# A change to a kernel

A Trainium2 kernel in raw Bass. Each change is traced through the code before it is run; then its result is given, and at the end why.

## The inputs

From the reference program:

~~~python
D_MODEL = 1024
BATCH = 1
SEQ = 512
DEPTH = 2
DEC_BATCH = 8
DEC_SEQ = 1
PAST_LEN = 1024
PAGE_SIZE = 128
DN_HEADS = 4
DN_DK = 128
DN_DV = 128
DN_CONV = 4
DN_CHUNK = 64
DA_HEADS = 4
DA_DH = 64
DA_DV = 2 * DA_DH
FFN_DIM = ((8 * D_MODEL // 3 + 127) // 128) * 128
PLE_DIM = 256
Q_BLOCK = 128
RMS_EPS = 1e-6
DN_QK = DN_HEADS * DN_DK
DN_V = DN_HEADS * DN_DV
DN_CONV_CH = 2 * DN_QK + DN_V
DA_QK = DA_HEADS * 2 * DA_DH
DA_V = DA_HEADS * DA_DV
IN_WIDTHS = (DN_CONV_CH, DN_V, DN_HEADS, DN_HEADS, DA_QK, DA_QK, DA_V, D_MODEL, D_MODEL)
D_IN = DN_CONV_CH + DN_V + 2 * DN_HEADS + 2 * DA_QK + DA_V + 2 * D_MODEL
kernel_name = "hybrid_deltanet_diffattn_macaron_step"
~~~

The reference program's inputs, by name, type and shape:

~~~text
x_prompt: float32 [1, 512, 1024]
x_sample: float32 [8, 1, 1024]
cache_k: float32 [2, 80, 128, 4, 128]
cache_v: float32 [2, 80, 128, 4, 128]
state_delta: float32 [2, 8, 4, 128, 128]
state_conv: float32 [2, 8, 3, 1536]
page_table: int32 [8, 8]
p_prompt: float32 [2, 1, 512, 256]
p_sample: float32 [2, 8, 1, 256]
norm_ffn1: float32 [2, 1024]
ffn1_w1: float32 [2, 1024, 2816]
ffn1_w3: float32 [2, 1024, 2816]
ffn1_w2: float32 [2, 2816, 1024]
norm_mix: float32 [2, 1024]
w_in: float32 [2, 1024, 5640]
dn_conv_w: float32 [2, 4, 1536]
dn_a_log: float32 [2, 4]
dn_dt_bias: float32 [2, 4]
dn_norm: float32 [2, 128]
da_lambda_q1: float32 [2, 64]
da_lambda_k1: float32 [2, 64]
da_lambda_q2: float32 [2, 64]
da_lambda_k2: float32 [2, 64]
da_norm: float32 [2, 128]
w_a: float32 [2, 512, 1024]
w_b: float32 [2, 512, 1024]
w_o: float32 [2, 1024, 1024]
norm_ffn2: float32 [2, 1024]
ffn2_w1: float32 [2, 1024, 2816]
ffn2_w3: float32 [2, 1024, 2816]
ffn2_w2: float32 [2, 2816, 1024]
norm_ple: float32 [2, 1024]
w_ple_gate: float32 [2, 1024, 1024]
w_ple: float32 [2, 256, 1024]
norm_final: float32 [1024]
~~~

## The kernel

This version passes the check below. Parts that the changes do not touch are left out, as marked.

~~~python
import math
from contextlib import ExitStack
import numpy as np
import concourse.bass as bass
from concourse import mybir
ALU = mybir.AluOpType
ACT = mybir.ActivationFunctionType
AXX = mybir.AxisListType.X
F32 = mybir.dt.float32
R32 = mybir.dt.float32r
I32 = mybir.dt.int32
P = 128
D = 1024
KD = D // P
# ... lines 15 to 18 left out
DEPTH = 2
H = 4
FF = 2816
KF = FF // P
GE = 10
# ... lines 24 to 42 left out
G_GAIN, G_CONV, G_VEC, G_LAM = 0, 76, 172, 174 + 4 * NV
NG = G_LAM + 8 * HD
CH = 64
# ... lines 46 to 107 left out
        self.sem, self.steps, self.iters, self.bias, self.count = sem, steps, iters, bias, 0
# ... lines 109 to 118 left out
def hybrid_trunk(nc, A, O):
    ctx = ExitStack()
    with ctx:
# ... lines 122 to 135 left out
        X = sb("X", [P, KD, T])
# ... lines 137 to 140 left out
        R = sb("R", [P, T])
        par = sb("par", [P, G_LAM])
        gains, convw, bcast = par[:, G_GAIN:G_CONV], par[:, G_CONV:G_VEC], par[:, G_VEC:G_LAM]
# ... lines 144 to 149 left out
        UHa, ULa = (at(n, [P, 4, 512], R32, ring_at + 8192 * k) for k, n in enumerate(("UHa", "ULa")))
        UHb, ULb = (at(n, [P, 3, 512], R32, ring_at + 16384 + 6144 * k) for k, n in enumerate(("UHb", "ULb")))
# ... lines 152 to 175 left out
        Gh = sb("Gh", [P, KF, T], R32)
        gl_at = top.at
        Gl = sb("Gl", [P, KF, T], R32)
# ... lines 179 to 181 left out
        XR = at("XR", [P, 6, 4, HT], R32, g_at + GE * T * 4)
# ... lines 183 to 185 left out
        XT = [at(f"XT{i}", [P, 2, 4, HT], R32, o) for i, o in enumerate(xt_at)]
        PWh, PWl = ([at(f"{n}{i}", [P, 4, 512], R32, o + k * 8192) for i, o in enumerate(pw_at)] for k, n in enumerate(("PWh", "PWl")))
        SS = [at(f"SS{i}", [P, 4, HT], F32, o) for i, o in enumerate((g_at + 4 * T * 4, g_at + 6 * T * 4, gl_at + 20 * T * 4))]
# ... lines 189 to 244 left out
        S, Sd, vn = hr.sb("S", [P, 2, H, P]), hr.sb("Sd", [P, H, P]), hr.sb("vn", [P, 2, 2 * P])
# ... lines 246 to 248 left out
        Lx, Lb = (at(n, [P, SEQ], F32, tmp_at + 2048 * m) for m, n in enumerate(("Lx", "Lb")))
        Zx, Eb = (at(n, [P, SEQ], F32, tb_at + 2048 * m) for m, n in enumerate(("Zx", "Eb")))
        Es = at("Es", [P, PAST], F32, tmp_at)
        Osb = at("Osb", [P, SEQ], F32, tmp_at + T * 4)
        bias = [at(f"bias{n}", [P, SEQ], F32, o) for n, o in enumerate((h_at + 2 * T * 4, tmp_at))]
# ... lines 254 to 259 left out
        kb = [at(f"kb{n}", [P, 4, SEQ], F32, o) for n, o in enumerate((ring_at, ring_at + 8192, ring_at + 16384, ring_at + 24576))]
# ... lines 261 to 273 left out
        yT = yr.sb("yT", [P, KD, T])
        ps = ctx.enter_context(nc.psum_tensor("ps", [P, 8, 512], F32))
# ... lines 276 to 278 left out
        def sem(name):
            return ctx.enter_context(nc.semaphore(name))
        NE = 102
        NH = 32
        NHS = 16
        FREE = 2
# ... lines 285 to 290 left out
        evac = sem("evac")
        hh_ready = sem("hh_ready")
        h_ready = sem("h_ready")
        ple_half, pg_ready, sg_ready, x_ready6 = (sem(n) for n in ("ple_half", "pg_ready", "sg_ready", "x_ready6"))
        sq_ready = sem("sq_ready")
        acc_ready = sem("acc_ready")
# ... lines 297 to 301 left out
        g_ready, gh_done, gv_done = sem("g_ready"), sem("gh_done"), sem("gv_done")
# ... lines 303 to 310 left out
        def pair(b):
            return ps[:, b:b + 2, 0:HT]
        def halves(t):
            return t.rearrange("p (a c) -> p a c", a=2)
        def track(name, steps, iters=1, bias=0):
            return Track(sem(name), steps.split(), iters, bias)
        levels = range(1, LV)
        PAGES_HELD = [s * NPAGE + h * 4 + g for h in range(2) for s in range(NSEQ) if h or s > 3 for g in range(4)]
        EARLY = {9: (0,), 10: (1,), 12: (2,), 13: (3,), 15: (4, 5)}
        VALUES = (1, 1, 1, 2, 1, 0, 1, 2, 1, 0, 1, 2, 0, 0, 0, 1, 1, 1)
        loads, late_loads, par_load, w_load, warm_ready = (
            sem(n) for n in ("loads", "late_loads", "par_load", "w_load", "warm_ready"))
        x_load = [sem(f"x_load{n}") for n in range(4)]
        start_dve, start_act = sem("start_dve"), sem("start_act")
        y_ready = sem("y_ready")
        half_product, half_evac2, half_gate, half_x, half_sq, half_sum, half_root, half_rec, half_r, half_ones = (
            sem(n) for n in ("half_product", "half_evac2", "half_gate", "half_x", "half_sq", "half_sum", "half_root", "half_rec", "half_r", "half_ones"))
        cv_ready = sem("cv_ready")
        cv_done = sem("cv_done")
        cm_load, ba_load, sc_load = sem("cm_load"), sem("ba_load"), sem("sc_load")
        tail_out, s_out, kv_out = (sem(n) for n in ("tail_out", "s_out", "kv_out"))
        st_out = [sem("st_out0"), sem("st_out1")]
        st_load, p_load = [sem("st_load0"), sem("st_load1")], sem("p_load")
        k_load = [sem(f"k_load{n}") for n in range(4)]
        t_pe = track("t_pe", "ba tok gcum sab")
        t_dve = track("t_dve", "csam ba bt ax g kdx sexp sab")
        t_act = track("t_act", "csam w beta softplus decays asam")
        l_act = track("l_act", "sq0 sq1 rt0 rt1", 4)
        l_pe = track("l_pe", "sum0 sum1", 4)
# ... lines 340 to 353 left out
        q_pe = track("q_pe", "k0 k1 own " + " ".join(f"k{j}" for j in range(2, 16)) + " p " + " ".join(f"v{j}" for j in range(16)) + " so")
        q_dve = track("q_dve", "qz own k0 max c pz o")
# ... lines 356 to 371 left out
        g_dve = track("g_dve", "m0 l0 m1 l1 m2 l2 m3 l3")
# ... lines 373 to 405 left out
        def _(sp_):
# ... lines 407 to 418 left out
            def ffn(L, nb, up, down, hid):
                for n in range(0 if L or hid else 1, KF):
                    if n == 1:
                        sp_.wait_ge(block_done, L * NB + nb + FREE)
# ... lines 423 to 426 left out
                for n in range(2 * KD):
# ... lines 428 to 433 left out
                    if hid and n == 1:
                        sp_.wait_ge(split_done, L * NB + nb + KF + FREE)
# ... lines 436 to 446 left out
            def x_in(n):
                sp_.dma_start(X[:, 2 * n:2 * n + 2, :], A["x"][:, 2 * n:2 * n + 2, :]).then_inc(x_load[n], 16)
# ... lines 449 to 459 left out
            for L in range(DEPTH):
                ffn(L, 0, A["ffn1_up"], A["ffn1_down"], 0)
                seq(L, B_IN, B_IN + 2)
                sp_.wait_ge(evac, L * NE + (FREE + 30))
# ... lines 464 to 477 left out
                sp_.wait_ge(evac, L * NE + 42 + FREE)
                sp_.dma_start(O["kv"][L], U[:, U_K:U_K + 2 * H, :]).then_inc(kv_out, 16)
                sp_.wait_ge(block_done, L * NB + (B_GATE - 1 + FREE))
                for t in range(2):
                    cache_pages(sp_, A["cache_k"], L, t, known)
                sp_.wait_ge(split_done, L * NB + (B_GATE - 1 + FREE))
                state_load(L, 1)
                sp_.wait_ge(block_done, L * NB + (B_GATE + FREE))
# ... lines 486 to 507 left out
                load(L, B_GATE + 1, 1, A["w_gate"][L, 1])
                sp_.wait_ge(a_pe.sem, a_pe.at("out3", L))
                for n in range(2, 8):
                    load(L, B_GATE + n, n % 2, A["w_gate"][L, n])
                for n in range(4):
                    load(L, B_GATE + 8 + n, n % 2, A["w_ab"][L, n])
                for n in range(4):
                    load(L, B_O + n, n % 2, A["w_o"][L, n])
                ffn(L, B_UP2, A["ffn2_up"], A["ffn2_down"], 1)
                for n in range(2):
                    load(L, B_PLE + n, n, A["w_ple"][L, n], cols=1024)
                for n in range(4):
                    load(L, B_PLE + 2 + n, n % 2, A["w_ple_gate"][L, n])
            for n, (m0, m1) in enumerate(((0, 2), (2, 4), (4, 6), (6, 7), (7, 8))):
                sp_.wait_ge(y_ready, m1)
                sp_.dma_start(O["y"][:, m0:m1, :], yT[:, m0:m1, :]).then_inc(outs, 16)
            sp_.wait_ge(outs, 16 * 5)
            sp_.wait_ge(tail_out, DEPTH * 32)
            sp_.wait_ge(s_out, DEPTH * 32)
            sp_.wait_ge(kv_out, DEPTH * 16)
            for b in range(2):
                sp_.wait_ge(st_out[b], DEPTH * 16)
        def eq(x):
            return x.unsqueeze(2).broadcast_to([x.shape[0], x.shape[1], P])
        def heads(x):
            return x.unsqueeze(1).broadcast_to([P, H, P])
        def bank4(b):
            return ps[:, b, :].rearrange("p (h c) -> p h c", h=H)
# ... lines 536 to 556 left out
        def _(pe):
            def product(slot, cols, ks, ms, rh, rl, bank, starts=True, stops=True, before=None, k0=0, at=0, done=block_done):
                for k in range(ks):
                    if before:
                        before(k)
                    for m in range(ms):
                        o = at + k * cols + m * P
                        h, l = whi[:, slot, o:o + P], wlo[:, slot, o:o + P]
                        for n, (w, x) in enumerate(((h, rh), (h, rl), (l, rh))):
                            for c in range(2):
                                last = nc.tensor.matmul(ps[:, bank + 2 * m + c, 0:HT], w,
                                                        x[:, k0 + k, c * HT:(c + 1) * HT],
                                                        start=starts and k == 0 and n == 0,
                                                        stop=stops and k == ks - 1 and n == 2)
                last.then_inc(done, 1)
            def split_ready(L, n):
                pe.wait_ge(split_done, L * NB + n + (FREE + 1))
            def banks_ready(L, u):
                pe.wait_ge(evac, L * NE + u + 1)
            def h_wait(L, nj):
                def wait(k):
                    pe.wait_ge(h_ready, L * NHS + (FREE + KD * (nj // 2) + k + 1))
                    if k == KD - 1:
                        norm_sum(L, nj)
                return wait
            def block8(L, n, u, p, nj, k=KD, rh=Hh, rl=Hl, before=None, k0=0):
                split_ready(L, n)
# ... lines 584 to 586 left out
                product(p, 256, k, 2, rh, rl, 4 * p, before=before, k0=k0)
            def block_low(L, n, u, i, mid=None):
                split_ready(L, n)
                for m in range(2):
# ... lines 591 to 595 left out
                    elif i:
                        pe.wait_ge(evac, L * NE + u + FREE)
                    for k in range(KD):
# ... lines 599 to 602 left out
                        for t, (w, x) in enumerate(((h, Hh), (h, Hl), (l, Hh))):
# ... lines 604 to 609 left out
            def norm_sum(L, nj):
                if L == 0 and nj == 0:
                    pe.wait_ge(loads, 16)
                pe.wait_ge(acc_ready, L * NH + KD * (nj + 1))
# ... lines 614 to 622 left out
            def first_pair(L, n, u, nj):
                block8(L, n, u, 0, nj, before=h_wait(L, nj))
# ... lines 625 to 630 left out
            def up_waits(L, nb, ub, hid, n, f):
                g, s = up_first(L, hid), formed(L, hid, 0)
                if f == 0:
                    pe.wait_ge(up_lo, 2 * n + (2 * g + 1))
                    pe.wait_ge(evac, L * NE + n + (ub + 1))
# ... lines 636 to 638 left out
                elif f == 4:
                    pe.wait_ge(split_done, n + (L * NB + nb + FREE + 1))
# ... lines 641 to 643 left out
            def up_product(p, f):
                for i in range(4):
                    w = slice(i * P, (i + 1) * P)
                    for t, (a, x) in enumerate(((WH[f], XH[f]), (WH[f], XL[f]), (WL[f], XH[f]))):
# ... lines 648 to 651 left out
            def up_block(L, nb, ub, hid, n, p, before=None):
                for f in range(7):
                    up_waits(L, nb, ub, hid, n, f)
                    if before and f == 1:
                        before()
                    up_product(p, f)
            def up_plain(L, nb, ub, hid, n, h, l, before=None):
                p = n % 2
                pe.wait_ge(up_lo, 2 * n + (2 * up_first(L, hid) + 2))
                pe.wait_ge(evac, L * NE + n + (ub + 1))
                for k in range(KD):
                    i, odd = divmod(k, 2)
                    if k == (0 if n else 1):
                        pe.wait_ge(split_done, n + (L * NB + nb + FREE + 1))
# ... lines 666 to 670 left out
                    if before:
                        before(k)
# ... lines 673 to 681 left out
            def ffn(L, nb, ub, nj, hid):
# ... lines 683 to 689 left out
                    if k == (1 if L else 3):
                        norm_sum(L, nj)
                up_plain(L, nb, ub, hid, 0, PWh[hid], PWl[hid], raw_part)
                if np == 1:
                    norm_sum(L, nj)
                for n in range(1, np):
                    up_plain(L, nb, ub, hid, n, *((UHa, ULa) if n % 2 else (PWh[hid], PWl[hid])), late_norm if n == 1 else None)
                up_block(L, nb, ub, hid, np, 1, all_forms)
                with pe.Fori((np + 1) // 2, KF // 2) as i:
                    for p in range(2):
                        up_block(L, nb, ub, hid, 2 * i + p, p)
                low = x * KF
                def eleventh(k):
                    if k == GE:
                        pe.wait_ge(gv_done, low + GE + 1)
                for q in range(2):
                    for hf in range(2):
                        for j in range(4):
                            split_ready(L, nb + KF + 8 * q + 4 * hf + j)
                            if hf == 0:
                                pe.wait_ge(evac, L * NE + FREE + ub + (KF + j + 1 if q else KF - 1 + j // 2))
                            if q or hf:
                                pe.wait_ge(gv_done, low + KF)
                            else:
                                pe.wait_ge(gv_done, low + GE)
                            product(j % 2, P, 11, 1, Gh, Gl, 2 * j, starts=hf == 0, stops=hf == 1, k0=11 * hf,
                                    before=eleventh if q + hf + j == 0 else None)
            def tr(out, in_, rows=P):
                return nc.tensor.transpose(out, in_, CC[0:rows, C_ID:C_ID + rows])
            def turned(b, where, in_, rows=P):
                out = ps[part(b), where[0], where[1]]
                return nc.tensor.matmul(out, in_, CC[0:rows, C_ID:C_ID + rows], start=True, stop=True)
            pe.wait_ge(warm_ready, 1)
            for n in range(7):
                nc.tensor.matmul(ps[:, 7, 0:HT], warm[:, 0:P], warm[:, :], start=True, stop=True)
            for L in range(DEPTH):
                ffn(L, 0, 0, 0, 0)
                first_pair(L, 38, 30, 1)
                with pe.Fori(1, 3) as i:
# ... lines 729 to 743 left out
                pe.wait_ge(evac, L * NE + (37 + FREE))
                for k in range(KD // 4):
                    for c in range(2):
                        for g in range(4):
                            last = nc.tensor.matmul(ps[32 * g:32 * g + 32, 4 + c, 0:HT], wbg[:, 4 * k + g, :],
                                                    X[:, 4 * k + g, c * HT:(c + 1) * HT], start=k == 0, stop=k == KD // 4 - 1)
# ... lines 750 to 825 left out
                def invert_first(G):
                    pe.wait_ge(d_pool.sem, d_pool.at(f"m0{G}", L))
# ... lines 828 to 890 left out
                def key(t):
                    s, half = t % NSEQ, t // NSEQ
                    cache_ready(pe, L, t)
                    if s == 0 and half:
                        pe.wait_ge(q_dve.sem, q_dve.at("k0", L))
# ... lines 896 to 1066 left out
                for i in range(NI + 2):
                    if i < NI:
                        att_scores(*divmod(i, 4))
                    if i >= 6 and i % 4 == 2:
                        att_out((i - 6) // 4)
                    if i > 1:
                        att_tr(*divmod(i - 2, 4))
# ... lines 1074 to 1108 left out
                pe.wait_ge(evac, L * NE + (52 + FREE))
                for t, (i, j) in enumerate(AB):
                    n = B_GATE + 8 + i
                    if j == 0:
                        split_ready(L, n)
# ... lines 1114 to 1116 left out
                    product(n % 2, 256, 4, 2, Yh, Yl, 4 * (t % 2), k0=4 * j, at=1024 * j, done=block_done if j else a_done)
                for i in range(4):
                    block8(L, B_O + i, 60 + i, i % 2, None, rh=Mh, rl=Ml,
                           before=(lambda k: pe.wait_ge(g_dve.sem, g_dve.at(f"l{k // 2}", L))) if i == 0 else None)
# ... lines 1121 to 1123 left out
                for i in range(4):
                    if i % 2 == 0:
                        split_ready(L, B_PLE + i // 2)
                    banks_ready(L, 94 + i)
                    product(i // 2, 512, 2, 2, PTh, PTl, 4 * (i % 2), at=256 * (i % 2), done=block_done if i % 2 else a_done)
# ... lines 1129 to 1132 left out
                for i in range(4):
                    split_ready(L, B_PLE + 2 + i)
# ... lines 1135 to 1137 left out
                    if i < 3:
                        product(i % 2, 256, KD, 2, Hh, Hl, 4 * (i % 2), before=None if i else ple_sum)
                    else:
                        product(1, 256, KD, 1, Hh, Hl, 4, done=ple_half)
                        if L + 1 < DEPTH:
                            product(1, 256, KD, 1, Hh, Hl, 6, at=P)
            for c in range(2):
                for k in range(KD):
                    o = k * 256 + P
                    h, l = whi[:, 1, o:o + P], wlo[:, 1, o:o + P]
                    for n, (w, x) in enumerate(((h, Hh), (h, Hl), (l, Hh))):
                        last = nc.tensor.matmul(ps[:, 6 + c, 0:HT], w, x[:, k, c * HT:(c + 1) * HT],
                                                start=k == 0 and n == 0, stop=k == KD - 1 and n == 2)
                last.then_inc(half_product, 1)
# ... lines 1152 to 1159 left out
            pe.wait_ge(half_ones, 1)
            pe.wait_ge(acc_ready, DEPTH * NH + KD - 2)
            for c in range(2):
                token_sums(accu, c, True, False)
            pe.wait_ge(sq_ready, DEPTH * NH + KD - 1)
            for c in range(2):
                token_sums(ta[:, 0, :], c, False, False)
            for c in range(2):
                pe.wait_ge(half_sq, c + 1)
                token_sums(ta[:, 1, :], c, False, True).then_inc(half_sum, 1)
            pe.wait_ge(half_rec, 1)
            pe.wait_ge(half_evac2, 2)
            n4 = HT - 2 * P
            for c in range(2):
                for q in range(2):
                    nc.tensor.matmul(ps[:, 6 + c, q * P:(q + 1) * P], R[:, 2 * c + q:2 * c + q + 1].broadcast_to([P, P]), ident,
                                     start=True, stop=True)
                last = nc.tensor.matmul(ps[:, 6 + c, 2 * P:HT], R[0:n4, 4 + c:5 + c].broadcast_to([n4, P]), CC[0:n4, C_ID:C_ID + n4],
                                        start=True, stop=True)
            last.then_inc(half_r, 1)
        def split_chunk_act(act, L, nj, m, par, ready):
# ... lines 1181 to 1183 left out
            nc.scalar.activation(col(Hh, m), Xc(m), ACT.Copy, scale=gain(L, nj, m)).then_inc(hh_ready, 1)
        def split_chunk_dve(dve, L, nj, m, par):
            dve.drain()
            dve.wait_ge(sq_ready, L * NH + KD * nj + m + 1)
            nc.vector.tensor_tensor(acc[:, :], acc[:, :], ta[:, par, :], ALU.add).then_inc(acc_ready, 1)
# ... lines 1189 to 1193 left out
        def Xc(m):
            return col(X, m)
        def at_s(x, s):
            return x[:, :, bass.ds(s, 1)].rearrange("p h o -> p (h o)")
        def gain(L, nj, m):
            return gains[:, bass.ds((L * NORMS + nj) * KD + m, 1)]
        def raw_act(act, L, nj, hid, m):
            i = m // 2
            if m % 2:
                nx = nc.scalar.activation(XR[:, 1:3, i, :], halves(X[:, m, :]), ACT.Copy, scale=gain(L, nj, m))
            else:
                nc.scalar.activation(XT[hid][:, 0, i, :], X[:, m, 0:HT], ACT.Copy, scale=gain(L, nj, m))
                nx = nc.scalar.activation(XR[:, 0, i, :], X[:, m, HT:T], ACT.Copy, scale=gain(L, nj, m))
            nx.then_inc(hx_hraw, 1)
        def raw_dve(dve, L, nj, hid, m):
# ... lines 1209 to 1213 left out
            if m % 2:
                nx = less(XR[:, 4:6, i, :], halves(X[:, m, :]), XR[:, 1:3, i, :])
            else:
                less(XT[hid][:, 1, i, :], X[:, m, 0:HT], XT[hid][:, 0, i, :])
                nx = less(XR[:, 3, i, :], X[:, m, HT:T], XR[:, 0, i, :])
            nx.then_inc(hx_raw, 1)
        def square_act(act, L, nj, m):
            if m > 1:
                act.wait_ge(acc_ready, L * NH + KD * nj + m - 1)
            nc.scalar.activation(ta[:, m % 2, :], X[:, m, :], ACT.Square).then_inc(sq_ready, 1)
        def square_dve(dve, L, nj, m):
            dve.wait_ge(sq_ready, L * NH + KD * nj + m + 1)
            nc.vector.tensor_tensor(accu[:, :], accu[:, :], ta[:, m % 2, :], ALU.add).then_inc(acc_ready, 1)
# ... lines 1227 to 1229 left out
        def form_scaled(act, L, nj, hid, i):
            if i:
                act.wait_ge(hx_sum, 4 * (2 * L + hid) + i)
            for q in range(2):
                nx = nc.scalar.activation(GX[:, 2 * q:2 * q + 2, :], halves(X[:, 2 * i + q, :]), ACT.Copy,
# ... lines 1235 to 1246 left out
        def form_high(act, L, hid, i):
            act.wait_ge(hx_sum, 4 * (2 * L + hid) + i + 1)
            nc.scalar.activation(HS[:, 0:4, i, :], staged(L, hid, i), ACT.Copy).then_inc(hx_hsum, 1)
# ... lines 1250 to 1255 left out
        def _(act):
            def A_(out, in_, func, **kw):
                return nc.scalar.activation(out, in_, func, **kw)
            def hi(L, n, p, i_half, cols=2048):
                act.wait_ge(block_done, L * NB + n + 1)
                act.wait_ge(raw_ready[p], L * (NB // 2 * 32) + i_half * 32 + 32)
                A_(whi[:, p, 0:cols], raw[:, p, 0:cols], ACT.Copy).then_inc(hi_done, 1)
            def norm_root(L, nj):
                act.wait_ge(sum_ready, L * NORMS + (nj + 1))
                if nj == 0:
                    A_(R[:, 0:504].rearrange("p (a c) -> p a c", a=2), ps[:, 0:2, HT:512], ACT.Sqrt, scale=1.0 / D, bias=eps)
                    A_(R[:, 504:T], ps[:, 2, HT:HT + 16], ACT.Sqrt, scale=1.0 / D, bias=eps).then_inc(rt_ready, 1)
                    return
                A_(halves(R[:, :]), pair(6 if nj % 2 else 4), ACT.Sqrt, scale=1.0 / D, bias=eps).then_inc(rt_ready, 1)
            def x_ready(L, u):
                return lambda: act.wait_ge(evac, L * NE + u + (FREE + 1))
            def plain_high(L, nb, hid, n, q):
# ... lines 1273 to 1279 left out
                A_(to, w, ACT.Copy).then_inc(hi_done if q else up_hi, 1 if q else 2)
            def up_high(L, nb, hid, n, g):
                if n == plain(L, hid):
                    act.wait_ge(block_done, L * NB + nb + (2 if n == 1 else n + 1))
                elif g == 2:
                    act.wait_ge(block_done, L * NB + nb + n - 1 + FREE + 1)
# ... lines 1286 to 1289 left out
                if g == 2:
                    A_(UHb[:, :, :], w[1][:, :, :], ACT.Copy).then_inc(hi_done, 1)
                else:
                    A_(UHa[:, 2 * g:2 * g + 2, :], w[0][:, 2 * g:2 * g + 2, :], ACT.Copy).then_inc(up_hi, 1)
            def up_out(L, hid, n, f):
# ... lines 1295 to 1299 left out
                A_(to, ps[:, 4 * p + bank, 0:HT], ACT.Copy).then_inc(up_copy, 1)
            def plain_v(L, hid, n):
# ... lines 1302 to 1304 left out
                A_(halves(tb[:, n % 2, :]), pair(4 * (n % 2) + 2), ACT.Copy, scale=-1.0).then_inc(evac, 1)
# ... lines 1306 to 1310 left out
            def gate_high(L, hid, n):
                act.wait_ge(g_ready, up_first(L, hid) + n + 1)
                A_(Gh[:, n, :], G0[:, n, :], ACT.Copy).then_inc(gh_done, 1)
            def down_high(L, n, s, cols=11 * P):
                act.wait_ge(block_done, L * NB + n + 1)
                act.wait_ge(raw_ready[s % 2], (L * NB + n) // 2 * 32 + 32)
                A_(whi[:, s % 2, 0:cols], rawd[s % 2][:, :], ACT.Copy).then_inc(hi_done, 1)
            def ffn(L, nb, ub, nj, hid):
# ... lines 1319 to 1324 left out
                for n in range(KF):
# ... lines 1326 to 1360 left out
                    if 0 < n <= GE:
# ... lines 1362 to 1368 left out
                gate_high(L, hid, GE)
                up_silu(L, hid, KF - 1)
                for n in range(GE + 1, KF):
                    gate_high(L, hid, n)
                for s in range(2 * KD):
                    if hid and s == 14:
                        act.wait_ge(p_load, L * 16 + 16)
                        A_(PTh[:, :, :], PT[:, :, :], ACT.Copy).then_inc(p_act.sem, 1)
                    if s + 2 < 2 * KD:
                        down_high(L, nb + KF + s + 2, s)
                    elif s == 14:
                        hi(L, nb + KF + 16, 0, nb // 2 + 19, cols=1024 if hid else 2048)
                    if s % 8 > 3:
                        m = s // 8 * 4 + s % 4
                        split_chunk_act(act, L, nj + 1, m, m % 2, x_ready(L, ub + KF + m))
                hi(L, nb + KF + 17, 1, nb // 2 + 19, cols=1024 if hid else 2048)
                if hid:
                    for p in range(2):
                        hi(L, B_PLE + 2 + p, p, B_PLE // 2 + 1)
                norm_root(L, nj + 1)
            act.wait_ge(warm_ready, 1)
            A_(R[:, 0:1], warm[:, 0:1], ACT.Copy)
            plain_high(0, 0, 0, 0, 0)
            for i in range(4):
                act.wait_ge(x_load[i], 16)
                if i == 0:
# ... lines 1395 to 1403 left out
            for L in range(DEPTH):
# ... lines 1405 to 1415 left out
                for k in range(KD):
                    last = A_(wbg[:, k, :], wba[:, k, :], ACT.Copy, scale=gain(L, 1, k))
# ... lines 1418 to 1423 left out
                def l2_root(i, p):
# ... lines 1425 to 1427 left out
                    A_(halves(ta[:, p, :]), pair(4), ACT.Sqrt, bias=eps).then_inc(l_act.sem, 1)
# ... lines 1429 to 1472 left out
                def values(p):
                    act.wait_ge(d_pe.sem, d_pe.at(f"vt{p}", L))
                    A_(Vt[:, p, :], ps[:, 1 + 2 * (p % 2), :], ACT.Copy).then_inc(d_act.on(f"vt{p}", L), 1)
                def first(G):
                    act.wait_ge(d_pe.sem, d_pe.at(f"u0{G}", L))
                    A_(Ui[:, G, :], ps[:, UB[G], :], ACT.Copy).then_inc(d_act.on(f"u0{G}", L), 1)
                def level_w(l, G):
                    act.wait_ge(d_pe.sem, d_pe.at(f"w{l}{G}", L))
                    A_(W[:, G, :], ps[:, WB[G], :], ACT.Copy).then_inc(d_act.on(f"w{l}{G}", L), 1)
                def level_u(l, G):
                    act.wait_ge(d_pe.sem, d_pe.at(f"u{l}{G}", L))
                    A_(Ui[:, G, :], ps[:, UB[G], :], ACT.Copy).then_inc(d_act.on(f"u{l}{G}", L), 1)
                def att_tok(h):
# ... lines 1486 to 1488 left out
                    A_(vtok[:, h % 2, :], ps[:, 6, :], ACT.Copy).then_inc(a_act.on(f"vt{h}", L), 1)
# ... lines 1490 to 1496 left out
                def att_tr(h, q):
                    act.wait_ge(a_pe.sem, a_pe.at(f"at{h}{q}", L))
                    A_(aT[:, 0:q + 1, q * P:(q + 1) * P], ps[:, 6, 0:(q + 1) * P].rearrange("p (t c) -> p t c", c=P), ACT.Copy
                       ).then_inc(a_act.on(f"at{h}{q}", L), 1)
                def att_out(h):
                    act.wait_ge(a_pe.sem, a_pe.at(f"out{h}", L))
                    A_(U[:, U_Q + h, 0:SEQ], ps[:, 7, :], ACT.Copy).then_inc(a_act.on(f"out{h}", L), 1)
                def scan_copy(n):
                    act.wait_ge(d_pe.sem, d_pe.at(f"c{n}", L))
                    A_(Vt[:, 0, n % 2 * 256:(n % 2 + 1) * 256], ps[:, 1 + n % 2, 256:512], ACT.Copy).then_inc(d_act.on(f"c{n}", L), 1)
                def scan_out(p):
                    act.wait_ge(d_pe.sem, d_pe.at(f"o{p}", L))
                    A_(U[:, 8:12, p * P:(p + 1) * P].rearrange("p h (y t) -> p h y t", y=2),
                       ps[:, 7, :].rearrange("p (y h t) -> p h y t", y=2, h=H), ACT.Copy).then_inc(d_act.on(f"o{p}", L), 1)
                def normal(m):
                    A_(Hh[:, m, :], X[:, m, :], ACT.Copy, scale=gain(L, 1, m)).then_inc(hg_done, 1)
# ... lines 1513 to 1536 left out
                for i in range(NI + 2):
                    if i >= 6 and i % 4 == 2:
                        att_out((i - 6) // 4)
                    if i > 1:
                        att_tr(*divmod(i - 2, 4))
# ... lines 1542 to 1545 left out
                    if i < NI:
                        if i > 1 and i % 4 == 1:
                            att_tok(i // 4)
                        att_exp(*divmod(i, 4))
# ... lines 1550 to 1558 left out
                A_(Osb[:, :], ps[:, 3, :], ACT.Copy).then_inc(q_act.on("os", L), 1)
# ... lines 1560 to 1571 left out
                def head_root(k):
# ... lines 1573 to 1575 left out
                    A_(halves(ta[:, k % 2, :]), pair(4 + 2 * (k % 2)), ACT.Sqrt, scale=1.0 / P, bias=eps).then_inc(n_act.on(f"rt{k}", L), 1)
                def head_high(k):
                    act.wait_ge(n_dve.sem, n_dve.at(f"y{k}", L))
                    A_(Yh[:, k, :], U[:, 8 + k if k < 4 else U_Q + k - 4, :], ACT.Copy).then_inc(n_act.on(f"yh{k}", L), 1)
                head_square(0)
                for j in range(8):
# ... lines 1582 to 1585 left out
                    act.wait_ge(evac, L * NE + (44 + j) + (FREE + 1))
# ... lines 1587 to 1589 left out
                for i in range(4):
                    hi(L, B_GATE + 10 + i, i % 2, 31 + i // 2)
                    act.wait_ge(g_dve.sem, g_dve.at(f"m{i}", L))
                    A_(Mh[:, 2 * i:2 * i + 2, :], sg[:, 0, 2 * i:2 * i + 2, :], ACT.Copy).then_inc(g_act.on(f"h{i}", L), 1)
# ... lines 1594 to 1608 left out
                for i in range(3):
                    if i < 2:
                        hi(L, B_PLE + 4 + i, i % 2, B_PLE // 2 + 2 + i // 2)
                    act.wait_ge(evac, L * NE + (98 + i) + (FREE + 1))
# ... lines 1613 to 1617 left out
                    for q in range(2):
                        if i:
                            act.wait_ge(acc_ready, L * NH + KD * 4 + 2 * i + q - 1)
# ... lines 1621 to 1628 left out
                act.wait_ge(x_ready6, L + 1)
                if L + 1 < DEPTH:
                    raw_act(act, L + 1, 0, 0, 6)
                act.wait_ge(acc_ready, L * NH + KD * 4 + 5)
                A_(ta[:, 0, :], Xc(6), ACT.Square).then_inc(sq_ready, 1)
                if L + 1 < DEPTH:
                    act.wait_ge(evac, L * NE + 101 + (FREE + 1))
# ... lines 1636 to 1640 left out
                    act.wait_ge(acc_ready, L * NH + KD * 4 + 6)
                    A_(ta[:, 1, :], Xc(7), ACT.Square).then_inc(sq_ready, 1)
            def gate_half(c):
                act.wait_ge(half_evac2, c + 1)
                A_(pg[:, 1, 1, c * HT:(c + 1) * HT], pg[:, 1, 1, c * HT:(c + 1) * HT], ACT.Sigmoid).then_inc(half_gate, 1)
            def square_half(c):
                act.wait_ge(half_x, c + 1)
                A_(ta[:, 1, c * HT:(c + 1) * HT], X[:, KD - 1, c * HT:(c + 1) * HT], ACT.Square).then_inc(half_sq, 1)
            act.wait_ge(acc_ready, DEPTH * NH + KD - 2)
            gate_half(0)
            square_half(0)
            gate_half(1)
            A_(nlam[:, 0:1], eps, ACT.Sqrt)
            square_half(1)
            act.wait_ge(half_sum, 2)
            A_(R[:, 0:6], ps[:, 4, 0:6], ACT.Sqrt, scale=1.0 / D, bias=eps).then_inc(half_root, 1)
        @block.gpsimd
        def _(pool):
            for s_, v in ((split_done, FREE), (block_done, FREE), (evac, FREE), (h_ready, FREE), (cv_done, 2)):
                pool.sem_inc(s_, v)
            def lo(L, n, p, cols=2048):
                pool.wait_ge(hi_done, L * NB + n + 1)
                nc.gpsimd.tensor_tensor(wlo[:, p, 0:cols], raw[:, p, 0:cols], whi[:, p, 0:cols].bitcast(F32), ALU.subtract
                                        ).then_inc(split_done, 1)
            def blocks(L, n0, pairs, cols=2048):
                with pool.Fori(0, pairs) as i:
                    for p in range(2):
                        lo(L, n0 + 2 * i + p, p, cols)
            for L in range(DEPTH):
                pool.wait_ge(split_done, L * NB + (46 + FREE))
# ... lines 1671 to 1698 left out
                        mask(l, G)
                pool.wait_ge(d_pe.sem, d_pe.at("w51", L))
                nc.gpsimd.memset(Pz[:, :, :], 0.0).then_inc(q_pool.on("pz", L), 1)
                for h in range(H):
                    if h > 1:
                        pool.wait_ge(a_dve.sem, a_dve.at(f"max{h - 2}3", L))
                    elif h:
                        pool.wait_ge(q_pe.sem, q_pe.at("p", L))
                    else:
                        pool.wait_ge(d_dve.sem, d_dve.at("kc1", L))
                    nc.gpsimd.tensor_scalar(bias[h % 2][:, :], CM[:, M_DIST:M_DIST + SEQ], CC[:, C_SLOPE + h:C_SLOPE + h + 1], None, ALU.mult
                                            ).then_inc(a_pool.on(f"b{h}", L), 1)
        @block.vector
        def _(dve):
            V = nc.vector
            def TT(out, a_, b_, op):
                return V.tensor_tensor(out, a_, b_, op)
            def done(L, n):
                dve.wait_ge(block_done, L * NB + n + (FREE + 1))
            def lo(L, n, p, cols=2048):
                dve.wait_ge(hi_done, L * NB + n + 1)
                TT(wlo[:, p, 0:cols], raw[:, p, 0:cols], whi[:, p, 0:cols].bitcast(F32), ALU.subtract).then_inc(split_done, 1)
            def norm_rec(L, nj):
                dve.wait_ge(rt_ready, L * NORMS + (nj + 1))
                V.reciprocal(R[:, :], R[:, :])
# ... lines 1724 to 1750 left out
            def up_u(L, nb, hid, n):
                done(L, nb + n)
                TT(halves(ta[:, n % 2, :]), pair(4 * (n % 2)), halves(R[:, :]), ALU.mult).then_inc(ta_ready, 1)
            def up_v(L, hid, n):
                v = halves(tb[:, n % 2, :])
                dve.wait_ge(up_copy, 4 * formed(L, hid, n) + 4)
                TT(v, pair(4 * (n % 2) + 2), v, ALU.add).then_inc(evac, 1)
# ... lines 1758 to 1761 left out
            def gate_low(L, hid, n):
                dve.wait_ge(gh_done, up_first(L, hid) + n + 1)
                TT(Gl[:, n, :], G0[:, n, :], Gh[:, n, :].bitcast(F32), ALU.subtract).then_inc(gv_done, 1)
# ... lines 1765 to 1767 left out
            def ffn(L, nb, ub, nj, hid):
# ... lines 1769 to 1776 left out
                for n in range(KF):
# ... lines 1778 to 1805 left out
                    if 1 < n < GE + 2:
                        gate_low(L, hid, n - 2)
                    if n == 0:
                        norm_rec(L, nj)
                    if n == 1 and L == 0 and not hid:
                        lambdas()
                    if L == 0 and 0 < n < np:
                        form_sums(dve, L, hid, n - 1)
                        form_low(dve, L, hid, n - 1)
                V.memset(acc[:, :], 0.0)
                down_low(L, nb + KF, 0)
                up_u(L, nb, hid, KF - 1)
                up_v(L, hid, KF - 1)
                down_low(L, nb + KF + 1, 1)
                up_g(L, hid, KF - 1)
                gate_low(L, hid, GE)
                for s in range(2 * KD):
                    m = s // 8 * 4 + s % 4
                    for n in range(GE + 1 + 4 * s, min(GE + 5 + 4 * s, KF)):
                        gate_low(L, hid, n)
                    if hid and s == 14:
                        dve.wait_ge(p_act.sem, p_act.at("hi", L))
                        TT(PTl[:, :, :], PT[:, :, :], PTh[:, :, :].bitcast(F32), ALU.subtract).then_inc(p_dve.sem, 1)
                    if s % 8 > 3:
                        done(L, nb + KF + s)
                        TT(halves(dt[:, :]), pair(2 * (s % 4)), halves(R[:, :]), ALU.mult)
                        dve.drain()
                        V.scalar_tensor_tensor(out=X[:, m, :], in0=dt[:, :], scalar=-0.5, in1=X[:, m, :],
                                               op0=ALU.mult, op1=ALU.add).then_inc(evac, 1)
                    if s + 2 < 2 * KD:
                        down_low(L, nb + KF + s + 2, s)
                    elif s == 14:
                        lo(L, nb + KF + 16, 0, 1024 if hid else 2048)
                    if s % 8 > 3:
                        split_chunk_dve(dve, L, nj + 1, m, m % 2)
                lo(L, nb + KF + 17, 1, 1024 if hid else 2048)
                if not hid:
                    norm_rec(L, nj + 1)
            def to_u(L, n, c, p):
                done(L, n)
                for q in range(2):
                    last = TT(halves(col(U, c + q)), pair(4 * p + 2 * q), halves(R[:, :]), ALU.mult)
                last.then_inc(evac, 1)
            V.memset(warm[:, :], 0.0).then_inc(warm_ready, 1)
            V.memset(accu[:, :], 0.0)
            plain_low(0, 0, 0, 0, 0)
            for m in range(KD):
# ... lines 1853 to 1870 left out
            for L in range(DEPTH):
# ... lines 1872 to 1896 left out
                def low_u(i):
                    u = U_Q + 2 * i if i < 6 else U_Z + 2 * (i - 6)
                    for m in range(2):
# ... lines 1900 to 1903 left out
                        TT(halves(U[:, u + m, :]), pair(2 * m), halves(R[:, :]), ALU.mult).then_inc(evac if m else half_evac, 1)
# ... lines 1905 to 1931 left out
                TT(halves(BA[:, :]), ps[:, 4:6, 0:HT], halves(R[:, :]), ALU.mult).then_inc(t_dve.on("ba", L), 1)
# ... lines 1933 to 1949 left out
                V.tensor_tensor(gda[:, :], gains[:, 74 + L:75 + L], CC[:, C_OML + L:C_OML + L + 1], ALU.mult)
# ... lines 1951 to 1963 left out
                for n, x in enumerate((sp, beta)):
# ... lines 1965 to 2063 left out
                def scores(half):
                    dve.wait_ge(q_pe.sem, q_pe.at(f"k{8 * half + 7}", L))
                    last = TT(Es[:, half * SEQ:(half + 1) * SEQ], CM[:, M_BIAS + half * SEQ:M_BIAS + (half + 1) * SEQ], ps[:, 6, :], ALU.add)
                    if half == 0:
                        last.then_inc(q_dve.on("k0", L), 1)
# ... lines 2069 to 2199 left out
                for i in range(NI + 1):
                    if i < NI:
                        att_max(*divmod(i, 4))
                    if i:
                        att_probs(*divmod(i - 1, 4))
# ... lines 2205 to 2210 left out
                dve.wait_ge(split_done, L * NB + (B_GATE + FREE))
                lo(L, B_GATE, 0)
                for m in range(KD):
# ... lines 2214 to 2216 left out
                    V.scalar_tensor_tensor(out=Hl[:, m, :], in0=X[:, m, :], scalar=gain(L, 1, m), in1=Hh[:, m, :].bitcast(F32),
# ... lines 2218 to 2229 left out
                def gate_half(j, m):
# ... lines 2231 to 2234 left out
                    TT(halves(sg[:, j % 2, 2 * (j // 2) + m, :]), pair(2 * m), halves(R[:, :]), ALU.mult
                       ).then_inc(evac if m else half_evac, 1)
                def head_norm(k):
# ... lines 2238 to 2241 left out
                    last = V.scalar_tensor_tensor(out=y, in0=y, scalar=gains[:, 72 + L:73 + L] if k < 4 else gda[:, 0:1],
# ... lines 2243 to 2260 left out
                for t, (i, j) in enumerate(AB):
# ... lines 2262 to 2266 left out
                    for q in range(2):
                        x = sg[:, j, 2 * i + q, :]
                        last = TT(halves(x), pair(4 * (t % 2) + 2 * q), halves(x), ALU.mult)
                    last.then_inc(evac, 1)
# ... lines 2271 to 2278 left out
                for i in range(4):
                    done(L, B_O + i)
                    for q in range(2):
                        m = 2 * i + q
                        last = TT(halves(Xc(m)), pair(4 * (i % 2) + 2 * q), halves(Xc(m)), ALU.add)
                    last.then_inc(evac, 1)
# ... lines 2285 to 2297 left out
                for i in range(4):
# ... lines 2299 to 2302 left out
                    for q in range(2):
                        last = V.tensor_copy(halves(pu[:, 2 * i + q, :]), pair(4 * (i % 2) + 2 * q))
                    last.then_inc(evac, 1)
# ... lines 2306 to 2310 left out
                def square_sum(m):
                    dve.wait_ge(sq_ready, L * NH + KD * 4 + m + 1)
                    TT(accu[:, :], accu[:, :], ta[:, m % 2, :], ALU.add).then_inc(acc_ready, 1)
                    dve.drain()
                for i in range(3):
                    done(L, B_PLE + 2 + i)
                    for q in range(2):
                        last = TT(halves(pg[:, i % 2, q, :]), pair(4 * (i % 2) + 2 * q), halves(R[:, :]), ALU.mult)
                    last.then_inc(evac, 1)
# ... lines 2320 to 2327 left out
                    TT(X[:, 2 * i:2 * i + 2, :], X[:, 2 * i:2 * i + 2, :], pg[:, i % 2, :, :], ALU.add).then_inc(e_dve.sem, 1)
# ... lines 2329 to 2338 left out
                TT(halves(pg[:, 1, 0, :]), pair(4), halves(R[:, :]), ALU.mult).then_inc(pg_ready, 1)
                if L + 1 == DEPTH:
                    dve.drain()
                    V.memset(ps[:, 4, 4:6], 1.0).then_inc(half_ones, 1)
# ... lines 2343 to 2346 left out
                TT(X[:, 6, :], X[:, 6, :], pg[:, 1, 0, :], ALU.add).then_inc(x_ready6, 1)
                square_sum(5)
                if L + 1 < DEPTH:
                    raw_dve(dve, L + 1, 0, 0, 6)
                    done(L, B_PLE + 5)
                    TT(halves(pg[:, 1, 1, :]), pair(6), halves(R[:, :]), ALU.mult).then_inc(evac, 1)
# ... lines 2353 to 2356 left out
                    TT(X[:, 7, :], X[:, 7, :], pg[:, 1, 1, :], ALU.add).then_inc(e_dve.sem, 1)
# ... lines 2358 to 2361 left out
                    square_sum(7)
            for c in range(2):
                t = slice(c * HT, (c + 1) * HT)
                dve.wait_ge(half_product, c + 1)
                TT(pg[:, 1, 1, t], ps[:, 6 + c, 0:HT], R[:, t], ALU.mult).then_inc(half_evac2, 1)
                dve.wait_ge(half_gate, c + 1)
                TT(pg[:, 1, 1, t], pg[:, 1, 1, t], pu[:, 7, t], ALU.mult)
                dve.drain()
                TT(X[:, KD - 1, t], X[:, KD - 1, t], pg[:, 1, 1, t], ALU.add).then_inc(half_x, 1)
            dve.wait_ge(half_root, 1)
            V.reciprocal(R[:, 0:6], R[:, 0:6]).then_inc(half_rec, 1)
            dve.wait_ge(half_r, 1)
            for m in range(KD):
                V.scalar_tensor_tensor(out=halves(yT[:, m, :]), in0=halves(X[:, m, :]), scalar=gains[:, 64 + m:65 + m], in1=pair(6),
                                       op0=ALU.mult, op1=ALU.mult).then_inc(y_ready, 1)
_CONST = dict(const_core=core_constants, const_mix=mixer_constants)
_OUTS = [
    ("y", (P, KD, T)), ("kv", (DEPTH, P, 2 * H, T)), ("delta_prompt", (DEPTH, 1, H, P, P)),
    ("conv_tail", (DEPTH, P, NCONV, 11)), ("conv_old", (DEPTH, P, NCONV, 2 * NSEQ)), ("delta_sample", (DEPTH, NSEQ, H, P, P)),
]
def up_blocks(w1, w3):
    w = np.stack([w.reshape(DEPTH, KD // 2, 2, P, KF, P) for w in (w1, w3)], axis=5).transpose(0, 4, 3, 2, 5, 1, 6)
    return np.stack([w[:, :, :, a, b] for a, b in ((0, 0), (1, 0), (1, 1), (0, 1))], axis=3).reshape(DEPTH, KF, P, 2048)
def down_blocks(w2):
    return w2.reshape(DEPTH, 2, 11, P, 2, 4, P).transpose(0, 4, 1, 5, 3, 2, 6).reshape(DEPTH, 2 * KD, P, 11 * P)
def col_blocks(w, k, cols):
    n = w.shape[2] // cols
    return w.reshape(DEPTH, k, P, n, cols).transpose(0, 3, 2, 1, 4).reshape(DEPTH, n, P, k * cols)
def features(x, k):
    return x.reshape(-1, k, P).transpose(2, 1, 0)
def layout(a):
    o = {}
    o["x"] = features(np.concatenate([a["x_prompt"][0], a["x_sample"][:, 0]], 0), KD)
    o["p"] = np.stack([features(np.concatenate([a["p_prompt"][l, 0], a["p_sample"][l, :, 0]], 0), 2) for l in range(DEPTH)])
    g = [a[n][l] for l in range(DEPTH) for n in ("norm_ffn1", "norm_mix", "norm_ffn2", "norm_ple")] + [a["norm_final"]]
    g = np.concatenate([x.reshape(KD, P) for x in g] + [a["dn_norm"], a["da_norm"]], 0)
    conv = a["dn_conv_w"].reshape(DEPTH * CONV * NCONV, P)
    lam = [a["da_lambda_" + n].reshape(-1) for n in ("q1", "q2", "k1", "k2")]
    both = np.stack([a["dn_a_log"], a["dn_dt_bias"]])
    halves = np.repeat(both.reshape(2, DEPTH, 1, H // 2, 2).repeat(8, 2).reshape(2 * DEPTH, 16, 2).transpose(2, 0, 1), CH, 0)
    whole = np.broadcast_to(both.reshape(1, 2 * DEPTH, H), (P, 2 * DEPTH, H))
    gate = np.concatenate([halves, whole], 2).reshape(P, 4 * NV)
    lam = np.broadcast_to(np.concatenate(lam), (P, 8 * HD))
    o["par"] = np.concatenate([g.T, conv.T, np.zeros((P, 2), np.float32), gate, lam], 1)
    o["state_conv"] = a["state_conv"].reshape(DEPTH, NSEQ, 3, NCONV, P).transpose(0, 4, 3, 2, 1).reshape(DEPTH, P, NCONV, 24)
    w = a["w_in"]
    o["w_in"] = col_blocks(np.concatenate([w[:, :, 0:IN_Z], w[:, :, IN_Q:IN_GA], w[:, :, IN_Z:IN_BA]], 2), KD, 256)
    o["w_ba"] = w[:, :, IN_BA:IN_BA + 32].reshape(DEPTH, KD, P, 32).transpose(0, 2, 1, 3)
    ga, gb = col_blocks(w[:, :, IN_GA:IN_GB], KD, 256), col_blocks(w[:, :, IN_GB:], KD, 256)
    o["w_gate"] = np.stack([ga, gb], 2).reshape(DEPTH, 8, P, 2048)
# ... lines 2412 to 2418 left out
    o["cache_k"] = a["cache_k"].transpose(0, 1, 4, 3, 2).reshape(DEPTH, -1, P, SEQ)
    o["cache_v"] = a["cache_v"].reshape(DEPTH, -1, P, SEQ)
# ... lines 2421 to 2423 left out
def tokens(x):
    return np.ascontiguousarray(x.transpose(2, 1, 0)).reshape(T, -1)
def kernel(**inputs):
# ... lines 2427 to 2441 left out
    kv = np.stack([tokens(x) for x in r["kv"]]).reshape(DEPTH, T, 2, H, P)
    tail = r["conv_tail"].transpose(0, 3, 2, 1).reshape(DEPTH, 11, NCONV * P)
    old = r["conv_old"].reshape(DEPTH, P, NCONV, 2, NSEQ).transpose(0, 4, 3, 2, 1).reshape(DEPTH, NSEQ, 2, NCONV * P)
# ... lines 2445 to 2449 left out
~~~

## The check

Each version is built for the chip and then run in the instruction-level simulator with its race detector on. The run must end, and the outputs must be finite and agree with the reference within bounds. A version can fail by a data race, a semaphore race, a deadlock, NaN or inf, wrong values, a read of memory that it has not written, or a refusal by the build. The simulator fills memory that was never written with NaN and refuses most reads of bytes that still belong to an earlier tile.

## Change 1, to the kernel above

~~~diff
--- before.py
+++ after.py
@@ -322,9 +322,9 @@
             sem(n) for n in ("loads", "late_loads", "par_load", "w_load", "warm_ready"))
         x_load = [sem(f"x_load{n}") for n in range(4)]
         start_dve, start_act = sem("start_dve"), sem("start_act")
-        y_ready = sem("y_ready")
-        half_product, half_evac2, half_gate, half_x, half_sq, half_sum, half_root, half_rec, half_r, half_ones = (
-            sem(n) for n in ("half_product", "half_evac2", "half_gate", "half_x", "half_sq", "half_sum", "half_root", "half_rec", "half_r", "half_ones"))
+        y_ready, y_pool = sem("y_ready"), sem("y_pool")
+        half_product, half_evac2, half_gate, half_x, half_sq, half_sum, half_root, half_rec, half_r, half_ones, half_copy = (
+            sem(n) for n in ("half_product", "half_evac2", "half_gate", "half_x", "half_sq", "half_sum", "half_root", "half_rec", "half_r", "half_ones", "half_copy"))
         cv_ready = sem("cv_ready")
         cv_done = sem("cv_done")
         cm_load, ba_load, sc_load = sem("cm_load"), sem("ba_load"), sem("sc_load")
@@ -518,8 +518,11 @@
                     load(L, B_PLE + n, n, A["w_ple"][L, n], cols=1024)
                 for n in range(4):
                     load(L, B_PLE + 2 + n, n % 2, A["w_ple_gate"][L, n])
-            for n, (m0, m1) in enumerate(((0, 2), (2, 4), (4, 6), (6, 7), (7, 8))):
-                sp_.wait_ge(y_ready, m1)
+            for n, (m0, m1) in enumerate(((0, 2), (2, 4), (6, 7), (4, 6), (7, 8))):
+                if m0 > 5:
+                    sp_.wait_ge(y_pool, m1 - 6)
+                else:
+                    sp_.wait_ge(y_ready, m1)
                 sp_.dma_start(O["y"][:, m0:m1, :], yT[:, m0:m1, :]).then_inc(outs, 16)
             sp_.wait_ge(outs, 16 * 5)
             sp_.wait_ge(tail_out, DEPTH * 32)
@@ -1654,6 +1657,8 @@
             square_half(1)
             act.wait_ge(half_sum, 2)
             A_(R[:, 0:6], ps[:, 4, 0:6], ACT.Sqrt, scale=1.0 / D, bias=eps).then_inc(half_root, 1)
+            act.wait_ge(half_r, 1)
+            A_(halves(R[:, :]), pair(6), ACT.Copy).then_inc(half_copy, 1)
         @block.gpsimd
         def _(pool):
             for s_, v in ((split_done, FREE), (block_done, FREE), (evac, FREE), (h_ready, FREE), (cv_done, 2)):
@@ -1708,6 +1713,14 @@
                         pool.wait_ge(d_dve.sem, d_dve.at("kc1", L))
                     nc.gpsimd.tensor_scalar(bias[h % 2][:, :], CM[:, M_DIST:M_DIST + SEQ], CC[:, C_SLOPE + h:C_SLOPE + h + 1], None, ALU.mult
                                             ).then_inc(a_pool.on(f"b{h}", L), 1)
+            for m in range(6, KD):
+                pool.wait_ge(acc_ready if m == 6 else half_x, DEPTH * NH + KD - 2 if m == 6 else 2)
+                pool.wait_ge(x_ready6, DEPTH)
+                nc.gpsimd.tensor_scalar(yT[:, m, :], X[:, m, :], gains[:, 64 + m:65 + m], None, ALU.mult)
+            pool.drain()
+            pool.wait_ge(half_copy, 1)
+            for m in range(6, KD):
+                nc.gpsimd.tensor_tensor(yT[:, m, :], yT[:, m, :], R[:, :], ALU.mult).then_inc(y_pool, 1)
         @block.vector
         def _(dve):
             V = nc.vector
@@ -2371,7 +2384,7 @@
             dve.wait_ge(half_root, 1)
             V.reciprocal(R[:, 0:6], R[:, 0:6]).then_inc(half_rec, 1)
             dve.wait_ge(half_r, 1)
-            for m in range(KD):
+            for m in range(6):
                 V.scalar_tensor_tensor(out=halves(yT[:, m, :]), in0=halves(X[:, m, :]), scalar=gains[:, 64 + m:65 + m], in1=pair(6),
                                        op0=ALU.mult, op1=ALU.mult).then_inc(y_ready, 1)
 _CONST = dict(const_core=core_constants, const_mix=mixer_constants)
~~~

### Trace

1. The diff, hunk by hunk.
 - Semaphores: `y_pool` and `half_copy` are added.
 - SP tail: the output order becomes (0,2), (2,4), (6,7), (4,6), (7,8). Chunks with `m0 > 5` wait on `y_pool`.
 - ACT tail: after `half_root` it waits `half_r` 1, then copies `pair(6)` (PSUM banks 6 and 7) into all of `R` and increments `half_copy`.
 - Pool tail: two `tensor_scalar` ops from X chunks 6 and 7 into `yT`, a drain, a wait on `half_copy`, then two in-place multiplies by `R` that increment `y_pool`.
 - DVE tail: the last loop runs over `range(6)` instead of `range(KD)`.

2. SP counts. The trips give (0,2): `y_ready` 2; (2,4): `y_ready` 4; (6,7): `y_pool` 7-6 = 1; (4,6): `y_ready` 6; (7,8): `y_pool` 2. DVE now makes six increments of `y_ready`, and the largest wait is 6. Pool makes two increments of `y_pool`, and the largest wait is 2. The DMAs still number five, so `outs` reaches 80 = 16 * 5. Each semaphore has one incrementing engine here. All eight chunks are stored once.

3. Can Pool's waits be reached? For m = 6 it waits `acc_ready` at 2*32 + 8 - 2 = 70. In layer 1, `square_sum(5)` follows sums 0 to 4, and L*NH + KD*4 = 64, so its increment makes 70. PE already waits for the same number. The printed tail has no later `acc_ready` increment in the last layer, and a larger count would still satisfy `wait_ge`. `x_ready6` gets one increment per layer, so `DEPTH` = 2 arrives. For m = 7 the wait is `half_x` 2, made in the c = 1 trip. The repeated `x_ready6` wait is already met.

4. Cycle check. DVE's `half_x` depends on `half_product` and `half_gate`, neither of which needs Pool. `half_copy` needs `half_r`, which needs `half_rec` and `half_evac2`. No engine waits on Pool's new tail except SP, at the end. Pool's preceding work is the layer loop, whose consumers precede the last norm. No cycle appears.

5. Is X final when Pool reads it? Chunk 6 is last written by `TT(X[:, 6, :], ...).then_inc(x_ready6, 1)`. The later layer-1 uses printed are reads, such as ACT's Square of `Xc(6)`. Chunk 7 is written in two halves, c = 0 and c = 1, each with a `half_x` increment, and Pool waits for 2. Both writes are on DVE, which the Trainium skill (PSUM page) calls strict FIFO. `gains` was already used by DVE and ACT long before. These reads close.

6. Pool to Pool. `tensor_scalar` writes `yT[:, m, :]` and `tensor_tensor` reads it back on the same partitions. Between them stand `pool.drain()` and the `half_copy` wait, and a drain waits for the engine to go idle. Each core also stays within its own 16 partitions. All operands are float32 in SBUF; none of the Pool operands is PSUM. The shapes are [P, T] on each side, and the pointer scalar is [P, 1]. In-place output over in0 is exact overlap and elementwise.

7. Who still uses `R` when ACT overwrites it?
 - DVE reads `R[:, t]` for the gate in both trips; ACT has passed `half_evac2` 2 in `gate_half(1)`.
 - DVE's reciprocal of `R[:, 0:6]` increments `half_rec`. PE waits for it, then reads the columns of `R` in six matmuls, and only the last increments `half_r`.
 - Matmuls complete in program order, so `half_r` 1 covers all six reads and the writes of banks 6 and 7.
 ACT's wait on `half_r` therefore orders every earlier reader and writer of `R`. DVE's last loop takes `pair(6)` rather than `R`. Pool reads `R` only after `half_copy`.

8. Is the copied value complete? The bank 6+c columns written are 0:128, 128:256 and 256:HT. With HT = 260, that is all of `ps[:, 6+c, 0:HT]`. `halves(R)` is [P, 2, HT], matching `pair(6)`. So `R[:, t]` becomes the broadcast reciprocal root. The result is (x * gain) * r, against DVE's x * gain * r in the same order. The values agree.

9. The early write to `yT`. Before, it was first written after `half_r`; now chunk 6 is written while PE may still run the last products from `whi`, `wlo`, `Hh` and `Hl`, and DVE still reads `pu` and `pg`. Does `yT` share bytes with any of those? It comes from `yr`, whose placement is in the omitted lines 261 to 273. The alias question cannot be settled on the printed lines, and no printed line shows an overlap with a live buffer. Within `yT`, DVE writes chunks 0 to 5 and Pool writes 6 and 7, which are disjoint.

10. PSUM banks 6 and 7 after `half_r`. ACT's copy and DVE's first `scalar_tensor_tensor` with `in1=pair(6)` both start on `half_r` 1, and nothing orders one against the other. Both only read, so the bytes cannot differ by order and there is no read/write hazard. The Trainium skill's PSUM page does say that two engines reading one bank and quadrant at once collide on the chip, ScalarE read with VectorE read included. Whether the check's detector treats two reads as a conflict is not shown; a detector of unordered accesses to bytes needs at least one write. This is the remaining exposure.

11. Neighbours. ACT's Sqrt to `R[:, 0:6]` precedes its full copy, with `half_root`, `half_rec` and `half_r` chained between them. DVE's shortened loop drops no wait. SP's final waits are unchanged, and the stores of chunks 6 and 7 follow Pool's completion increments.

12. Weighing. Counts, values and legality close. The riskiest new accesses are ACT's shared read of banks 6 and 7 and Pool's early `yT` write. ACT's overwrite of `R` is closed by `act.wait_ge(half_r, 1)`. If something fails, it would be a bank conflict on `pair(6)` or an alias of `yT`, both of kind B. The forecast leans to a pass in the simulator, with real doubt from the read-against-read rule.

Verdict before the run: it passes the check (chance of passing: 64 in 100).

### Result

The version failed with a data race.

~~~text
PsumBankConflict: PSUM bank conflict (core 0): Activation READ(ps) and the earlier DVE READ(ps) both use PSUM bank 6, partitions 0-31, and nothing orders them: the earlier instruction is DVE instruction #2373 and engine Activation is only synchronized with DVE instructions through #2367.
Prior Instruction I-28048 : DVE TensorScalarPtr out=[dt.float32@yT_188_set+2600:[[4160, 128], [1, 520]]] in=[dt.float32@X_49_set+2600:[[4160, 128], [1, 520]], dt.float32@par_54_set+69:[[254, 128], [1, 1]], dt.float32@ps_set+3072:[[4096, 128], [512, 2], [1, 260]]] op0=AluOpType.mult reverse0=False op1=AluOpType.mult reverse1=False apply_transpose=False is_tensor_scalar_addr=False is_scalar_tensor_tensor=True is_tensor_tensor_scan=False negate_second_output=False  update:S[y_ready]++1
Current Instruction I-23158 : ACT Activation wait:S[half_r]>=1 out=[dt.float32@R_53_set:[[520, 128], [1, 520]]] in=[dt.float32@ps_set+3072:[[4096, 128], [512, 2], [1, 260]], 0, 1, 0] func=ActivationFunctionType.Copy  update:S[half_copy]++1
~~~

## Why change 1 failed

Another version passed the same check. Against the failing version (the hunks that bear on the fault; 7 others are left out):

~~~diff
--- before.py
+++ after.py
@@ -1657,8 +1653,6 @@
             square_half(1)
             act.wait_ge(half_sum, 2)
             A_(R[:, 0:6], ps[:, 4, 0:6], ACT.Sqrt, scale=1.0 / D, bias=eps).then_inc(half_root, 1)
-            act.wait_ge(half_r, 1)
-            A_(halves(R[:, :]), pair(6), ACT.Copy).then_inc(half_copy, 1)
         @block.gpsimd
         def _(pool):
             for s_, v in ((split_done, FREE), (block_done, FREE), (evac, FREE), (h_ready, FREE), (cv_done, 2)):
@@ -1713,14 +1707,6 @@
                         pool.wait_ge(d_dve.sem, d_dve.at("kc1", L))
                     nc.gpsimd.tensor_scalar(bias[h % 2][:, :], CM[:, M_DIST:M_DIST + SEQ], CC[:, C_SLOPE + h:C_SLOPE + h + 1], None, ALU.mult
                                             ).then_inc(a_pool.on(f"b{h}", L), 1)
-            for m in range(6, KD):
-                pool.wait_ge(acc_ready if m == 6 else half_x, DEPTH * NH + KD - 2 if m == 6 else 2)
-                pool.wait_ge(x_ready6, DEPTH)
-                nc.gpsimd.tensor_scalar(yT[:, m, :], X[:, m, :], gains[:, 64 + m:65 + m], None, ALU.mult)
-            pool.drain()
-            pool.wait_ge(half_copy, 1)
-            for m in range(6, KD):
-                nc.gpsimd.tensor_tensor(yT[:, m, :], yT[:, m, :], R[:, :], ALU.mult).then_inc(y_pool, 1)
         @block.vector
         def _(dve):
             V = nc.vector
@@ -2384,7 +2369,7 @@
             dve.wait_ge(half_root, 1)
             V.reciprocal(R[:, 0:6], R[:, 0:6]).then_inc(half_rec, 1)
             dve.wait_ge(half_r, 1)
-            for m in range(6):
+            for m in range(KD):
                 V.scalar_tensor_tensor(out=halves(yT[:, m, :]), in0=halves(X[:, m, :]), scalar=gains[:, 64 + m:65 + m], in1=pair(6),
                                        op0=ALU.mult, op1=ALU.mult).then_inc(y_ready, 1)
 _CONST = dict(const_core=core_constants, const_mix=mixer_constants)
~~~

After the last PE matmul increments `half_r`, two engines are released by the same value. ACT waits `act.wait_ge(half_r, 1)` and runs `A_(halves(R[:, :]), pair(6), ACT.Copy)`. DVE waits `dve.wait_ge(half_r, 1)` and runs six `scalar_tensor_tensor` with `in1=pair(6)`. Both read PSUM banks 6 and 7 on all 128 partitions, and neither waits for the other.

The message pairs ACT's copy with DVE #2373. Its offsets `yT_188_set+2600` and `X_49_set+2600` are 5 * 520, and `par_54_set+69` is 64 + 5, so it is the m = 5 trip. ACT is synchronized through #2367, six instructions earlier. That is likely the reciprocal behind `half_rec`, which reaches ACT through PE and `half_r`.

The deciding rule is in the message and in the Trainium skill's PSUM page: two engines on one bank and quadrant must be ordered, two reads included.

The repair deletes ACT's wait and copy together with Pool's use of the copied `R`, and returns DVE's loop to `range(KD)`. DVE is then the only reader of `pair(6)` after `half_r`, so this is a cure, not a silenced check. A chip would be exposed too: that page measured ScalarE read against VectorE read in one bank and quadrant raising the collision error, with mostly wrong data. This kernel on a chip: not run.

The trace in hindsight. Step 10 named the exact pair, then discounted it, while keeping it as "the remaining exposure": "Both only read, so the bytes cannot differ by order and there is no read/write hazard". It assumed that the detector needs a write. The printed check does not say how it treats two reads of one bank, but the skill page that step 10 itself cites says that colliding reads return wrong data, so "the bytes cannot differ by order" is false on the chip. The two waits on `half_r` 1 and the two uses of `pair(6)` were enough to settle it before the run. Step 12 then weighed this as doubt although nothing ordered the pair on any schedule.

Step 9's question about `yT` sharing bytes with live buffers stays unsettled; the message does not speak of it. The passing version has no such early Pool write, since `yT` is written only after `half_r`. The counts in steps 2 and 3 (6, 2, 80, 70) recount correctly, and step 8's HT = 260 agrees with the message's `[1, 260]`.

To carry over. When a change gives a second engine a read of a PSUM bank that another engine also reads after the same semaphore, look for an order between the two reads themselves. Two unordered reads of one bank and quadrant already count as a conflict.
